# A change to a kernel

A Trainium2 kernel in raw Bass. Each change is traced through the code before it is run; then its result is given, and at the end why.

## The inputs

From the reference program:

~~~python
D_MODEL = 1024
BATCH = 1
SEQ = 256
DEPTH = 2
GRID_W = 64
CTX_LEN = 256
EPS = 1e-6
N_MOD = 9
DN_HEADS = 4
DN_HEAD_DIM = 128
DN_WIDTH = DN_HEADS * DN_HEAD_DIM
CONV_WIDTH = 3
DN_CHUNK = 64
DIFF_HEADS = 4
DIFF_QK_DIM = 64
DIFF_V_DIM = 2 * DIFF_QK_DIM
DIFF_WIDTH = DIFF_HEADS * DIFF_V_DIM
Q_BLOCK = 128
ROPE_BASE = 10000.0
RET_HEADS = 8
RET_KEY_DIM = D_MODEL // RET_HEADS
RET_VALUE_DIM = 2 * RET_KEY_DIM
RET_V_WIDTH = RET_HEADS * RET_VALUE_DIM
RET_CHUNK = 64
D_FF = 2816
N_AB_LAYERS = (DEPTH + 1) // 2
N_RET_LAYERS = DEPTH // 2
AB_SIZES = [DN_WIDTH] * 4 + [2 * DN_HEADS] * 2 + [DIFF_WIDTH] * 3
AB_IN = sum(AB_SIZES)
RET_SIZES = [RET_HEADS * RET_KEY_DIM] * 2 + [RET_V_WIDTH] * 2
RET_IN = sum(RET_SIZES)
kernel_name = "hybrid_deltanet_diffattn_retention_macaron_dit"
F32 = jnp.float32
~~~

The reference program's inputs, by name, type and shape:

~~~text
x: float32 [1, 256, 1024]
c: float32 [1, 1024]
ctx: float32 [1, 256, 1024]
c_ctx: float32 [1024]
ada_w: float32 [2, 1024, 9216]
ada_b: float32 [2, 9216]
norm_w: float32 [2, 3, 1024]
final_norm_w: float32 [1024]
ffn_w_in: float32 [2, 2, 1024, 5632]
ffn_w_out: float32 [2, 2, 2816, 1024]
ab_w_in: float32 [1, 1024, 3600]
ab_conv_w: float32 [1, 3, 1536]
dn_A_log: float32 [1, 2, 4]
dn_dt_bias: float32 [1, 2, 4]
dn_norm_w: float32 [1, 128]
diff_lambda: float32 [1, 4, 64]
diff_subln_w: float32 [1, 128]
ab_w_out: float32 [1, 1024, 1024]
ret_w_in: float32 [1, 1024, 6144]
ret_decay_logit: float32 [1, 2, 8]
ret_w_out: float32 [1, 2048, 1024]
~~~

## The kernel

This version passes the check below. Parts that the changes do not touch are left out, as marked.

~~~python
import math
import numpy as np
import concourse.bass as bass
from concourse import mybir
F32 = mybir.dt.float32
F32R = mybir.dt.float32r
BF16 = mybir.dt.bfloat16
ALU = mybir.AluOpType
ACT = mybir.ActivationFunctionType
AX = mybir.AxisListType
P = 128
D = 1024
KD = D // P
SEQ = 256
T = 2 * SEQ
NT = T // P
# ... lines 17 to 19 left out
DNH, DFH, RH = 4, 4, 8
# ... lines 21 to 23 left out
CTX, LAT = slice(0, SEQ), slice(SEQ, T)
NEG = -1.0e30
LEVELS = 7
C_ID, C_ONE, C_TRIF, C_TRIB, C_CUTF, C_CUTB, C_ROTD, C_ROTR = range(8)
C_COSD, C_SIND = 8 * P, 8 * P + SEQ
NCONST = 8 * P + 2 * SEQ
def constants():
# ... lines 31 to 46 left out
    inv = f32(10000.0) ** (-np.arange(0, axis, 2, dtype=f32) / f32(axis))
    tok = np.arange(SEQ)
    row, col = (tok // 64).astype(f32), (tok % 64).astype(f32)
    ang = np.zeros((P, SEQ), f32)
    for p in range(P):
# ... lines 52 to 63 stand in the diff
    ret = [np.asarray(t, f32).reshape(2, P, SEQ).transpose(1, 0, 2).reshape(P, 2 * SEQ) for t in tables]
    invr = f32(10000.0) ** (-np.linspace(0.0, 1.0, 64, dtype=f32))
    angr = np.concatenate([invr, invr])[:, None] * tok[None, :].astype(f32)
    ret = np.concatenate(ret + [np.cos(angr), np.sin(angr)], axis=1).astype(f32)
    return const.astype(f32), levels, ret
class Tally:
    def __init__(self, sem):
        self.sem, self.n, self.i, self.k = sem, 0, 0, 0
    def inc(self, instruction, by=1):
        instruction.then_inc(self.sem, by)
        self.n += by
# ... lines 75 to 77 left out
        self.i, self.k, self.at = i, k, self.n
    def wait_by(self, eng):
        eng.wait_ge(self.sem, self.now())
# ... lines 81 to 84 left out
def stages(names):
    return {name: n + 1 for n, name in enumerate(names)}
def build(nc, a):
    sems = {}
    def sem(name):
        if name not in sems:
            sems[name] = nc.alloc_semaphore(name)
        return sems[name]
# ... lines 93 to 95 left out
    def put(name, shape, dt=F32, at=None):
        size = int(np.prod(shape[1:])) * (2 if dt == BF16 else 4)
        if at is None:
            at = cursor[0]
            cursor[0] += (size + 31) // 32 * 32
            assert cursor[0] <= end, (name, cursor[0], end)
        return nc.alloc_sbuf_tensor_at(name, shape, dt, offset=at), at
    x, _ = put("x", [P, KD, T])
    h_hi, at_h = put("h_hi", [P, KD, T], F32R)
    h_lo, _ = put("h_lo", [P, KD, T], F32R)
# ... lines 106 to 112 left out
    silu_c, _ = put("silu_c", [P, 2, D])
    ada_product, _ = put("ada_product", [P, D], BF16)
    at_r = cursor[0]
    cursor[0] += 72 * 1024
    sil, at_sil = put("sil", [P, 2, T])
    prod, at_prod = put("prod", [P, 2, T])
    const, _ = put("const", [P, NCONST])
    mcol, _ = put("mcol", [P, 2, NADA])
    mbias, _ = put("mbias", [P, NADA])
    norm_g, _ = put("norm_g", [P, 7, KD])
    mod, _ = put("mod", [P, 6, 3, 2, KD])
    mod_tmp, _ = put("mod_tmp", [P, 2, KD])
    conv_w, _ = put("conv_w", [P, 12, 3])
    vecs, _ = put("vecs", [P, 8])
    gate_in, _ = put("gate_in", [P, 2, 32])
    small, _ = put("small", [P, 512])
    hid_hi, _ = put("hid_hi", [P, FA, T], F32R, at=at_r)
    hid_lo, _ = put("hid_lo", [P, FA, T], F32R, at=at_r + FA * T * 4)
    ada0, _ = put("ada0", [P, KD, D], at=at_r)
    c_cols = small[:, 440:440 + 2 * KD]
    KB = 1024
    dn, _ = put("dn", [P, 4, DNH, T], at=at_r)
    df, _ = put("df", [P, 3 * DFH, T], at=at_r + 32 * KB)
    df_v, _ = put("df_v", [P, NT, DFH, P], at=at_r + 56 * KB)
    df_o, _ = put("df_o", [P, NT, DFH, P], at=at_r + 64 * KB)
# ... lines 138 to 151 stand in the diff
    df_sq, _ = put("df_sq", [P, NT * DFH, P], at=at_r)
    y_df, _ = put("y_df", [P, DFH, T], at=at_h + 24 * KB)
    rq, _ = put("rq", [P, RH, SEQ], at=at_r)
    rk, _ = put("rk", [P, RH, T], at=at_r + 8 * KB)
    rv, _ = put("rv", [P, NT, 2 * D], at=at_r + 24 * KB)
    rg, _ = put("rg", [P, 16, SEQ], at=at_r + 56 * KB)
    ry_hi, _ = put("ry_hi", [P, 16, SEQ], F32R, at=at_r + 56 * KB)
    ry_lo, _ = put("ry_lo", [P, 16, SEQ], F32R, at=at_r + 8 * KB)
    rc, _ = put("rc", [P, 12 * SEQ], at=at_ada)
# ... lines 161 to 164 left out
    r_square, _ = put("r_square", [P, 2 * SEQ], at=at_h + 28 * KB)
    ps = nc.alloc_psum_tensor("ps", [P, 8, 512], F32)
    NRM = 4
    def c_(i):
        return const[:, i * P:(i + 1) * P]
    ident, ones = c_(C_ID), c_(C_ONE)
    def over(ap, n):
        return ap.unsqueeze(1).to_broadcast([P, n, ap.shape[1]])
    def spread(ap, n):
        return ap.unsqueeze(2).to_broadcast([P, ap.shape[1], n])
    runs = []
    def run(name, n, elems, source):
        s0 = sum(r[2] for r in runs)
# ... lines 178 to 203 left out
    R = {r[0]: r for r in runs}
    STEPS = sum(r[2] for r in runs)
    ELEMS = [r[3] for r in runs for _ in range(r[2])]
    def walk(eng, name, body, tallies=(), skip=0):
        _, s0, n, _, _ = R[name]
# ... lines 209 to 254 left out
        for part, nf in (("a", FA), ("b", FB)):
# ... lines 256 to 258 left out
    ADA_SHIFT = KD
    ADA_START = 2 * KD
    c_loaded, x_loaded = sem("c_loaded"), sem("x_loaded")
    ada0_ready, ada0_done = [sem(f"ada0_ready{k}") for k in range(KD)], sem("ada0_done")
    def sp_program(sp):
# ... lines 264 to 267 left out
        sp.dma_start(const[:], a["const"]).then_inc(x_loaded, 16)
# ... lines 269 to 277 left out
        for name, s0, n, elems, source in runs:
# ... lines 279 to 283 left out
            first = 0
            if s0 == 0:
                load(0, 0, 0, wait=False)
                load(1, 1, 1, wait=False)
                first = 2
# ... lines 289 to 302 left out
    def pool_program(pool):
        def tile(t, slot, wait=True):
            if wait:
                pool.wait_ge(ada_dot, 2 * t - 2)
            index = t if isinstance(t, int) and t < ADA_SHIFT else t - ADA_START + ADA_SHIFT
# ... lines 308 to 310 left out
            tile(t, t % 2, wait=t >= 2)
        for t in range(2):
            pool.wait_ge(ada_dot, 2 * (ADA_SHIFT - 1 + t))
            tile(ADA_START + t, t, wait=False)
# ... lines 315 to 321 stand in the diff
        pool_retention(pool)
    def split_hi(act, s, slot, elems):
        act.wait_ge(raw_ready[slot], 8 * (s - slot) + 16)
        if not (isinstance(s, int) and s < 2):
            act.wait_ge(step_done, s - 1)
        act.activation(w_hi[slot][:, 0:elems], w_raw[slot][:, 0:elems], ACT.Copy).then_inc(hi_ready, 1)
    def act_up(act, name, cols):
        n = cols.stop - cols.start
        def body(s, slot, r, ahead):
# ... lines 331 to 335 left out
            act.activation(hid_hi[:, bass.ds(r, 1), cols].rearrange("p a n -> p (a n)"), prod[:, slot, 0:n],
                           ACT.Copy).then_inc(hidden_hi, 1)
# ... lines 338 to 357 left out
    warm_root, _ = put("warm_root", [P, 1])
    warmed = sem("warmed")
    def act_down_norm(act, name, norm, cols):
        s0 = R[name][1]
# ... lines 362 to 369 left out
    def act_root(act, norm, t0, scale):
        k = norms.index(norm)
        act.wait_ge(ssq_done, sums_before(norm) + (KD if norm == "n00" else 1))
        act.activation(norm_columns(norm, t0, 0), ps[:, NRM, t0:NT], ACT.Sqrt, bias=vecs[:, 2:3],
                       scale=scale).then_inc(root_done, 1)
# ... lines 375 to 442 left out
    order_v = Tally(sem("vector_order"))
# ... lines 444 to 477 left out
        total = streams[-1][1].stop - streams[0][1].start
# ... lines 479 to 507 left out
        order_v.inc(dve.scalar_tensor_tensor(out=mod[:, k, 0], in0=mod_tmp[:], scalar=1.0,
                                             in1=over(norm_g[:, k, :], 2), op0=ALU.add, op1=ALU.mult))
# ... lines 510 to 520 left out
        first = 320 + 16 * norms.index(norm) + at
# ... lines 522 to 621 left out
    def products(pe, out, slot, off, nk, rhs_hi, rhs_lo, first=True, last=True):
# ... lines 623 to 653 left out
        s0 = R[name][1]
# ... lines 655 to 675 left out
    def pe_rstd(pe, norm, t0):
        pe.wait_ge(inverse_done, norms.index(norm) + 1)
        inverse = norm_columns(norm, 0, 8)
# ... lines 679 to 683 left out
        for part, nf in (("a", FA), ("b", FB)):
# ... lines 685 to 688 left out
    def tensor_program(pe):
# ... lines 690 to 694 left out
        for k in range(KD):
            pe.wait_ge(ada0_ready[k], 16)
            for n in range(KD):
                mm = pe.matmul(ps[:, 5, 2 * n:2 * n + 2], ada0[:, k, n * P:(n + 1) * P],
                               c_cols[:, 2 * k:2 * k + 2], start=k == 0 and n == 0, stop=k == KD - 1,
                               skip_group_check=True)
# ... lines 701 to 709 left out
        pe_down(pe, "about", KD, lambda k: h_hi[:, k, :], lambda k: h_lo[:, k, :], ALL, norm="n02",
                ready=about_ready)
# ... lines 712 to 717 left out
        pe_down(pe, "retout", 16, lambda k: ry_hi[:, k, :], lambda k: ry_lo[:, k, :], LAT, norm="n12", t0=2,
                ready=lambda k: pe.wait_ge(r_lo, k // 2 + 1))
# ... lines 720 to 724 left out
    S_Z_END = R["about"][1]
    ab_turned, ab_placed = sem("ab_turned"), sem("ab_placed")
    gates, _ = put("gates", [P, 12, 32])
    ab_tok, G_Y, G_ABS, G_EXP, G_S, G_S2, G_POLY, G_OUT = (gates[:, n, :] for n in range(8))
    log_decay, beta, g_tmp = gates[:, 8, :], gates[:, 9, :], gates[:, 10, :]
# ... lines 730 to 737 stand in the diff
    at_mixed = [put(f"at_mixed{i}", [P, T], at=at_r + (8 + 2 * i) * KB)[0] for i in range(2)]
    at_turned = [put(f"at_turned{i}", [P, T], at=at_r + (12 + 2 * i) * KB)[0] for i in range(2)]
    abs_ready, exp_ready = sem("abs_ready"), sem("exp_ready")
# ... lines 741 to 760 left out
        order_v.inc(dve.scalar_tensor_tensor(out=p, in0=p, scalar=1.0, in1=s, op0=ALU.add, op1=ALU.mult))
        order_v.inc(dve.tensor_scalar(ab, y, 0.0, None, ALU.max))
        order_v.wait_by(dve)
        order_v.inc(dve.scalar_tensor_tensor(out=out, in0=p, scalar=2.0, in1=ab, op0=ALU.mult, op1=ALU.add))
        order_v.wait_by(dve)
    def act_softplus(act, n, use):
        act.wait_ge(abs_ready, use)
        act.activation(G_EXP[:, 0:n], G_ABS[:, 0:n], ACT.Exp, scale=-1.0).then_inc(exp_ready, 1)
# ... lines 769 to 816 left out
        for kt in range(nk // P):
# ... lines 818 to 824 left out
        for kt in range(nk // P):
# ... lines 826 to 903 left out
    conv_center, conv_out = sem("conv_center"), sem("conv_out")
    gate_exp, gates_ready = sem("gate_exp"), sem("gates_ready")
# ... lines 906 to 908 left out
    k_tok_done, v_tok_done = sem("k_tok_done"), sem("v_tok_done")
    k_back, k_feat_done = sem("k_back"), sem("k_feat_done")
# ... lines 911 to 1001 left out
    df_turned, df_placed = sem("df_turned"), sem("df_placed")
# ... lines 1003 to 1027 left out
    def act_turn_df(act):
        for t in range(NT):
            act.wait_ge(df_turned, t + 1)
            act.activation(y_df[:, :, t * P:(t + 1) * P], ps[:, (7, 4)[t % 2], :].rearrange("p (h d) -> p h d", h=4),
                           ACT.Copy, scale=vecs[:, 1:2]).then_inc(df_placed, 1)
    def pe_qk_sums(pe):
        pe.wait_ge(qk_squared, 1)
        for w in range(2):
            for t in range(NT):
                for h in range(DNH):
                    col = 16 * w + 4 * t + h
# ... lines 1039 to 1041 left out
    def pe_turn_kv(pe):
        pe.wait_ge(acc_free, S_Z_END + 2)
        pe.wait_ge(qk_inverse, 1)
        for t in range(NT):
            tt = slice(t * P, (t + 1) * P)
            if t >= 2:
                pe.wait_ge(k_tok_done, t - 1)
                pe.wait_ge(v_tok_done, t - 1)
# ... lines 1050 to 1058 left out
    def pe_turn_back(pe, t):
        pe.wait_ge(k_tok_done, t + 1)
        if t >= 2:
            pe.wait_ge(k_feat_done, t - 1)
# ... lines 1063 to 1065 left out
    def act_turn_kv(act):
        act_turn_df(act)
        act.dma_start(levels[:], a["levels"]).then_inc(levels_ready, 16)
        for t in range(NT + 1):
            if t < NT:
                act.wait_ge(v_turned_dn, t + 1)
                act.activation(v_tok[:, t].rearrange("p h d -> p (h d)"), ps[:, 2 + t % 2, :], ACT.Copy) \
                   .then_inc(v_tok_done, 1)
            if t:
                act.wait_ge(k_back, t)
                act.activation(dn[:, 1, :, (t - 1) * P:t * P],
                               ps[:, 6 - t % 2, :].rearrange("p (h d) -> p h d", h=4), ACT.Copy).then_inc(k_feat_done, 1)
        act.wait_ge(acc_free, S_Z_END + 2)
        act_silu_z(act, 1)
    def dve_turn_kv(dve):
        for t in range(NT):
# ... lines 1082 to 1304 stand in the diff
    o_heads = dn_o[:].rearrange("p t h d -> p (t h) d")
    o_stat = [small[:, 112 + 16 * n:128 + 16 * n] for n in range(3)]
# ... lines 1307 to 1313 stand in the diff
        act.activation(warm_root[:], vecs[:, 2:3], ACT.Sqrt).then_inc(warmed, 1)
        deltanet_done(act)
        def split(c):
            act.activation(h_hi[:, c, :], y_chunk(c), ACT.Copy).then_inc(y_hi_done, 1)
# ... lines 1318 to 1322 left out
        act.activation(o_stat[1], o_stat[0], ACT.Sqrt, bias=vecs[:, 2:3], scale=1.0 / P).then_inc(o_rooted, 1)
# ... lines 1324 to 1328 left out
    def dve_merge(dve):
        deltanet_done(dve)
        def split(c):
            dve.wait_ge(y_hi_done, c + 1)
            dve.tensor_tensor(h_lo[:, c, :], y_chunk(c), h_hi[:, c, :].bitcast(F32), ALU.subtract).then_inc(y_lo_done, 1)
# ... lines 1334 to 1346 left out
        for half in range(2):
            hh = slice(8 * half, 8 * half + 8)
            dve.tensor_tensor(o_heads[:, hh], o_heads[:, hh], spread(o_stat[2][:, hh], P), ALU.mult).then_inc(o_scaled, 1)
# ... lines 1350 to 1418 left out
    lg, _ = put("lg", [P, 32])
    rs, _ = put("rs", [P, 2, 6])
# ... lines 1421 to 1423 left out
    r_turned, r_gated, r_hi, r_lo = (sem(f"ret_{n}") for n in ("turned", "gated", "hi", "lo"))
# ... lines 1425 to 1569 left out
        for name, out, total in (("retq", q_out, 0), ("retk", k_out, 4)):
# ... lines 1571 to 1668 left out
    const, levels, ret = constants()
# ... lines 1670 to 1705 left out
~~~

## The check

Each version is built for the chip and then run in the instruction-level simulator with its race detector on. The run must end, and the outputs must be finite and agree with the reference within bounds. A version can fail by a data race, a semaphore race, a deadlock, NaN or inf, wrong values, a read of memory that it has not written, or a refusal by the build. The simulator fills memory that was never written with NaN and refuses most reads of bytes that still belong to an earlier tile.

## Change 1, to the kernel above

~~~diff
--- before.py
+++ after.py
@@ -52,12 +52,12 @@
         q = p % 64
         ang[p] = (row if q < 32 else col) * inv[q % 16]
     const = np.concatenate([np.asarray(b, f32) for b in blocks] + [np.cos(ang), np.sin(ang)], axis=1)
-    levels = np.zeros((2, LEVELS, P, P), f32)
+    levels = np.zeros((LEVELS, P, P), f32)
     for s in range(LEVELS):
         b = 1 << s
         m = ((n // (2 * b)) == (j // (2 * b))) & ((n // b) % 2 == 1) & ((j // b) % 2 == 0)
-        levels[0, s], levels[1, s] = m, m.T
-    levels = np.ascontiguousarray(levels.transpose(2, 0, 1, 3).reshape(P, 2 * LEVELS * P))
+        levels[s] = m | m.T
+    levels = np.ascontiguousarray(levels.transpose(1, 0, 2).reshape(P, LEVELS * P))
     ii = np.arange(SEQ)[None, :].astype(f32)
     jj = np.arange(SEQ)[:, None].astype(f32)
     tables = [np.abs(ii - jj), (jj <= ii), (jj >= ii), SEQ + ii - jj, SEQ - ii + jj]
@@ -138,14 +138,29 @@
     k_tok, _ = put("k_tok", [P, NT, DNH, P], at=at_r + 32 * KB)
     v_tok, _ = put("v_tok", [P, NT, DNH, P], at=at_r + 40 * KB)
     dn_sq, _ = put("dn_sq", [P, 2, DNH, T], at=at_r + 48 * KB)
-    gram_t, delta_t, sys_t, cut_t, inv_n, inv_t, xbuf, v_new, state, k_stage = ([None, None] for _ in range(10))
-    spots = [at_r + 48 * KB + 2 * KB * i for i in range(8)] + [at_h + 2 * KB * i for i in range(12)]
+    decay, coup, cut, xb, nrm, trn, turned, k_decay, eg, q_eg = ([None, None] for _ in range(10))
+    state, v_new, resid = ([None, None] for _ in range(3))
+    spots = [at_r + (48 + 2 * i) * KB for i in range(8)] + [at_h + 2 * KB * i for i in range(12)]
+    for c in range(2):
+        s0 = spots[10 * c:10 * c + 10]
+        decay[c], _ = put(f"decay{c}", [P, 2, DNH, P], at=s0[0])
+        nrm[c], _ = put(f"inv{c}", [P, 2, DNH, P], at=s0[2])
+        k_decay[c], _ = put(f"k_decay{c}", [P, 2, DNH, P], at=s0[2])
+        trn[c], _ = put(f"inv_t{c}", [P, 2, DNH, P], at=s0[4])
+        coup[c], _ = put(f"coup{c}", [P, DNH, P], at=s0[6])
+        cut[c], _ = put(f"cut{c}", [P, DNH, P], at=s0[7])
+        xb[c], _ = put(f"xbuf{c}", [P, DNH, P], at=s0[8])
+        turned[c], _ = put(f"turned{c}", [P, DNH, P], at=s0[9])
+        eg[c], _ = put(f"grown{c}", [P, 2, DNH, P], at=at_ring + (0, 16)[c] * KB + 4 * KB)
+        q_eg[c], _ = put(f"q_grown{c}", [P, 2, DNH, P], at=(at_sil, at_prod)[c])
     for d in range(2):
-        for buf, name in ((delta_t, "decay_t"), (gram_t, "qk_t"), (sys_t, "sys_t"), (cut_t, "cut_t"),
-                          (inv_n, "inv"), (inv_t, "inv_t"), (xbuf, "xbuf"), (v_new, "v_new"),
-                          (state, "state"), (k_stage, "k_stage")):
-            buf[d], _ = put(f"{name}{d}", [P, DNH, P], at=spots.pop(0))
-    levels, _ = put("levels", [P, 2 * LEVELS * P], at=at_r + 64 * KB)
+        state[d], _ = put(f"state{d}", [P, DNH, P], at=at_ring - 16 * KB + (4 + 2 * d) * KB)
+        v_new[d], _ = put(f"v_new{d}", [P, DNH, P], at=at_ring - 8 * KB + (4 + 2 * d) * KB)
+        resid[d], _ = put(f"resid{d}", [P, DNH, P], at=at_ring + 8 * KB + (4 + 2 * d) * KB)
+    levels, _ = put("levels", [P, LEVELS * P], at=at_r + 64 * KB)
+    g_sums, _ = put("g_sums", [P, 3, 32], at=at_r + 68 * KB)
+    g_rest, _ = put("g_rest", [P, 2, 32], at=at_r + 68 * KB + 512)
+    g_exps, _ = put("g_exps", [P, 2, 32], at=at_r + 69 * KB)
     dn_o, _ = put("dn_o", [P, NT, DNH, P], at=at_r + 16 * KB)
     y_dn, _ = put("y_dn", [P, DNH, T], at=at_r)
     o_sq, _ = put("o_sq", [P, NT * DNH, P], at=at_r + 8 * KB)
@@ -315,7 +330,6 @@
         with pool.Fori(0, (ADA_BEFORE_DN - ADA_START - 2) // 2) as i:
             for b in range(2):
                 tile(ADA_START + 2 + 2 * i + b, b)
-        pool_deltanet(pool)
         with pool.Fori(0, (NADA - ADA_BEFORE_DN) // 2) as i:
             for b in range(2):
                 tile(ADA_BEFORE_DN + 2 * i + b, b)
@@ -730,8 +744,6 @@
     ab_raw, _ = put("ab_raw", [P, NT, 16])
     qk_inv = small[:, 460:492].rearrange("p (w t h) -> p w t h", w=2, t=NT)
     qk_root = small[:, 16:48].rearrange("p (w t h) -> p w t h", w=2, t=NT)
-    dsm, _ = put("dsm", [P, 2, 6, 4])
-    la_stage, _ = put("la_stage", [P, 2, 4])
     attn_s, _ = put("attn_s", [P, 6])
     attn_n, _ = put("attn_n", [P, 2, 12])
     at_probs = [put(f"at_probs{i}", [P, 2, T], at=at_r + 4 * KB * i)[0] for i in range(2)]
@@ -1082,223 +1094,309 @@
             dve.wait_ge(k_turned, t + 1)
             dve.tensor_tensor(k_tok[:, t], ps[:, t % 2, :].rearrange("p (h d) -> p h d", h=4),
                               spread(qk_inv[:, 1, t, :], P), ALU.mult).then_inc(k_tok_done, 1)
-        for d in range(2):
-            dve.memset(state[d][:], 0.0).then_inc(dn_dve[d], 1)
-    inverse = [f"{n}{l}" for l in range(1, LEVELS) for n in ("X", "TU")]
-    PE_ST = stages(["G", "KK", "QK", "X0"] + inverse + ["W", "V", "O", "S"])
-    ACT_ST = stages(["GC", "EG", "EL", "EC", "DEC", "DC"] + [f"X{l}" for l in range(1, LEVELS)] + ["WN"])
-    dve_stages = (["CUT", "DSUB", "SYS", "M0", "U0", "T0", "M1"]
-                  + [f"{n}{l + 1 if n == 'M' else l}" for l in range(1, LEVELS - 1) for n in ("M", "T", "U")]
-                  + ["KEG", "QE", "KDEC", "U6", "VN", "OUT", "ST"])
-    dve_stages.insert(dve_stages.index("U1") + 1, "QKM")
-    DVE_COUNT = len(dve_stages)
-    DVE_ST = stages(["START"] + dve_stages)
-    dn_pe = [sem(f"dn_products{d}") for d in range(2)]
-    dn_act = [sem(f"dn_scalar{d}") for d in range(2)]
-    dn_dve = [sem(f"dn_vector{d}") for d in range(2)]
-    staged = [sem(f"dn_staged{d}") for d in range(2)]
+    INV_PE = stages(["G", "KK", "QK", "X0"] + [f"{n}{l}" for l in range(1, LEVELS - 1) for n in "XCT"]
+                    + [f"X{LEVELS - 1}", f"T{LEVELS - 1}"])
+    INV_ACT = stages(["EG", "DEC", "FILL"] + [f"{n}{l}" for l in range(1, LEVELS) for n in "QX"])
+    INV_DVE = stages(["ARG", "SYS", "M0", "N0", "T0", "M1"]
+                     + ["M2", "N1", "T1", "GRAM", "M3", "N2", "T2", "QE", "M4", "N3", "T3", "KE",
+                        "M5", "N4", "T4", "M6", "N5", "T5", "T6", "KD"])
+    RUNS = [(s, b) for s in range(2) for b in range(2)]
+    def first(s, b):
+        return s == 0 and b == 0
+    def last(s, b):
+        return s == 1 and b == 1
+    ST_PE = stages([f"{n}{s}{b}" for s, b in RUNS for n in ("KS", "V", "O", "S")
+                    if not (n == "KS" and first(s, b)) and not (n == "S" and last(s, b))])
+    ST_DVE = stages([f"{n}{s}{b}" for s, b in RUNS for n in ("R", "VN", "OUT", "ST")
+                     if not (n == "R" and first(s, b)) and not (n == "ST" and last(s, b))
+                     and not (n == "OUT" and b == 0)])
+    iv_pe, iv_act, iv_dve = ([sem(f"dn_{n}{c}") for c in range(2)] for n in ("products", "scalar", "vector"))
+    st_pe, st_act, st_dve = ([sem(f"dn_scan_{n}{d}") for d in range(2)] for n in ("products", "scalar", "vector"))
+    g_summed, g_read, g_ready, g_grown = (sem(f"dn_g_{n}") for n in ("summed", "read", "ready", "grown"))
     CUTS, TRIS = (C_CUTF, C_CUTB), (C_TRIF, C_TRIB)
-    LAST = (P - 1, 0)
-    def need(eng, which, table, d, it, stage):
-        eng.wait_ge(which[d], it * (DVE_COUNT if table is DVE_ST else len(table)) + table[stage])
-    def chunk(d, stream, b):
-        return 2 * stream + (b if d == 0 else 1 - b)
+    def inv(eng, which, table, c, s, stage):
+        eng.wait_ge(which[c], s * len(table) + table[stage])
+    def scan(eng, which, table, d, stage):
+        eng.wait_ge(which[d], table[stage])
+    def chunk(d, s, b):
+        return 2 * s + (b if d == 0 else 1 - b)
     def heads(buf):
         return buf[:].rearrange("p h d -> p (h d)")
-    def joined(ap, l, side):
-        return ap.rearrange("p (n s b) -> p n s b", s=2, b=1 << l)[:, :, side, :]
+    def crossed(buf, l, h=None, other=False):
+        ap, w = buf[:], 1 << l
+        dims = [[P, DNH], [2, P // 2]] if l == 0 else [[2 * w, (DNH if h is None else 1) * P // (2 * w)]]
+        dims = [list(ap.ap[0])] + dims + [[DNH * P + (-w if other else w), 2]] + ([[1, w]] if l else [])
+        return bass.AP(ap.tensor, (w if other else 0) + (0 if h is None else P * h), dims)
+    def parted(ap, l):
+        if l == 0:
+            return ap.rearrange("p (h m s) -> p h m s", h=DNH, s=2)
+        return ap.rearrange("p (m s r) -> p m s r", s=2, r=1 << l)
+    ident_parted = bass.AP(const[:].tensor, C_ID * P, [list(const[:].ap[0]), [0, DNH], [2, P // 2], [1, 2]])
+    ident_other = bass.AP(const[:].tensor, C_ID * P + 1, [list(const[:].ap[0]), [0, DNH], [2, P // 2], [-1, 2]])
     def bank(n, d):
-        return ps[:, 2 * n + d, :]
+        return ps[:, 4 * d + n, :]
     def bank4(n, d):
         return bank(n, d).rearrange("p (h d) -> p h d", h=4)
-    def pool_deltanet(pool):
-        pool.wait_ge(k_feat_done, NT)
-        pool.wait_ge(gates_ready, 1)
-        for stream in range(2):
-            for b in range(2):
-                it = 2 * stream + b
-                for d in range(2):
-                    tt = chunk(d, stream, b)
-                    if it:
-                        need(pool, dn_pe, PE_ST, d, it - 1, "QK")
-                    pool.tensor_copy(k_stage[d][:], dn[:, 1, :, bass.ds(tt * P, P)]).then_inc(staged[d], 1)
-                    pool.tensor_copy(la_stage[:, d, :], log_decay[:, bass.ds(tt * 8 + 4 * d, 4)]).then_inc(staged[d], 1)
+    def both(ap):
+        return ap.unsqueeze(1).to_broadcast([P, 2, DNH, P])
+    def gate4(buf, tt, d):
+        return buf[:, tt * 8 + 4 * d:tt * 8 + 4 * d + 4]
+    def gate8(buf, tt):
+        return buf[:, tt * 8:tt * 8 + 8].rearrange("p (d h) -> p d h", d=2).unsqueeze(3).to_broadcast([P, 2, DNH, P])
     def pe_deltanet(pe):
+        pe.wait_ge(df_placed, NT)
+        pe.wait_ge(gates_ready, 1)
+        for n, m in enumerate((C_TRIF, C_TRIB, C_ONE)):
+            mm = pe.matmul(ps[:, 7, n * 32:(n + 1) * 32], c_(m), log_decay, start=True, stop=True)
+        mm.then_inc(g_summed, 1)
         pe.wait_ge(qk_inverse, 1)
         pe.wait_ge(k_feat_done, NT)
-        with pe.Fori(0, 2) as stream:
+        pe.wait_ge(k_tok_done, NT)
+        pe.wait_ge(v_tok_done, NT)
+        for s in range(2):
+            pe_invert(pe, s)
             for b in range(2):
-                it = 2 * stream + b
+                pe_scan(pe, s, b)
+    def pe_invert(pe, s):
+        for c in range(2):
+            tt = 2 * s + c
+            if s == 1:
                 for d in range(2):
-                    pe.wait_ge(staged[d], 2 * it + 2)
+                    scan(pe, st_dve, ST_DVE, d, "OUT01")
+                    scan(pe, st_dve, ST_DVE, d, "ST01")
+            for d in range(2):
+                for h in range(DNH):
+                    col = tt * 8 + 4 * d + h
+                    mm = pe.matmul(bank(d, c)[:, h * P:(h + 1) * P], log_decay[:, col:col + 1].to_broadcast([P, P]),
+                                   c_(TRIS[d]), start=True, stop=True)
+            mm.then_inc(iv_pe[c], 1)
+            k = [dn[:, 1, h, tt * P:(tt + 1) * P] for h in range(DNH)]
+            for h in range(DNH):
+                mm = pe.matmul(bank(2, c)[:, h * P:(h + 1) * P], k[h], k[h], start=True, stop=True)
+            mm.then_inc(iv_pe[c], 1)
+            if c == 1 and s == 0:
+                pe.wait_ge(g_read, 1)
+            for h in range(DNH):
+                mm = pe.matmul(bank(3, c)[:, h * P:(h + 1) * P], k[h], dn[:, 0, h, tt * P:(tt + 1) * P],
+                               start=True, stop=True)
+            mm.then_inc(iv_pe[c], 1)
+        for c in range(2):
+            inv(pe, iv_act, INV_ACT, c, s, "EG")
+            inv(pe, iv_dve, INV_DVE, c, s, "M0")
+            for h in range(DNH):
+                mm = pe.transpose(bank(0, c)[:, h * P:(h + 1) * P], cut[c][:, h, :], ident)
+            mm.then_inc(iv_pe[c], 1)
+        for l in range(1, LEVELS):
+            for c in range(2):
+                inv(pe, iv_act, INV_ACT, c, s, "FILL")
+                inv(pe, iv_dve, INV_DVE, c, s, f"N{l - 1}")
+                inv(pe, iv_dve, INV_DVE, c, s, f"M{l}")
+                for h in range(DNH):
+                    mm = pe.matmul(bank(0, c)[:, h * P:(h + 1) * P], cut[c][:, h, :], crossed(nrm[c], l, h),
+                                   start=True, stop=True)
+                mm.then_inc(iv_pe[c], 1)
+            for c in range(2):
+                inv(pe, iv_act, INV_ACT, c, s, f"X{l}")
+                if l < LEVELS - 1:
                     for h in range(DNH):
-                        pe.matmul(bank(0, d)[:, h * P:(h + 1) * P], la_stage[:, d, h:h + 1].to_broadcast([P, P]),
-                                  c_(TRIS[d]), start=True, stop=True)
-                    pe.matmul(bank(1, d)[:, 0:4], c_(TRIS[d]), la_stage[:, d, :], start=True, stop=True) \
-                      .then_inc(dn_pe[d], 1)
-                for d in range(2):
-                    need(pe, dn_dve, DVE_ST, d, it, "START")
-                    for h in range(DNH):
-                        mm = pe.matmul(bank(2, d)[:, h * P:(h + 1) * P], k_stage[d][:, h, :], k_stage[d][:, h, :],
+                        mm = pe.matmul(bank(1, c)[:, h * P:(h + 1) * P], turned[c][:, h, :], xb[c][:, h, :],
                                        start=True, stop=True)
-                    mm.then_inc(dn_pe[d], 1)
-                    for h in range(DNH):
-                        mm = pe.matmul(bank(3, d)[:, h * P:(h + 1) * P], k_stage[d][:, h, :],
-                                       dn[:, 0, h, bass.ds(chunk(d, stream, b) * P, P)], start=True, stop=True)
-                    mm.then_inc(dn_pe[d], 1)
-                for l in range(LEVELS):
+                    mm.then_inc(iv_pe[c], 1)
+                for h in range(DNH):
+                    mm = pe.matmul(bank(2, c)[:, h * P:(h + 1) * P], xb[c][:, h, :], turned[c][:, h, :],
+                                   start=True, stop=True)
+                mm.then_inc(iv_pe[c], 1)
+    def pe_scan(pe, s, b):
+        step = f"{s}{b}"
+        before = f"{(2 * s + b - 1) // 2}{(b + 1) % 2}"
+        if b == 0:
+            for c in range(2):
+                inv(pe, iv_dve, INV_DVE, c, s, "T6")
+        if not first(s, b):
+            for d in range(2):
+                c = chunk(d, s, b) % 2
+                scan(pe, st_dve, ST_DVE, d, "ST" + before)
+                inv(pe, iv_dve, INV_DVE, c, s, "KE")
+                for h in range(DNH):
+                    mm = pe.matmul(bank(0, d)[:, h * P:(h + 1) * P], eg[c][:, d, h, :], state[d][:, h, :],
+                                   start=True, stop=True)
+                mm.then_inc(st_pe[d], 1)
+            for d in range(2):
+                c = chunk(d, s, b) % 2
+                if b == 1:
+                    scan(pe, st_act, ST_ACT, d, f"OUT{s}0")
+                else:
+                    scan(pe, st_dve, ST_DVE, d, "OUT" + before)
+                for h in range(DNH):
+                    pe.matmul(bank(2, d)[:, h * P:(h + 1) * P], q_eg[c][:, d, h, :], state[d][:, h, :],
+                              start=h == 0, stop=False, skip_group_check=True)
+        for d in range(2):
+            tt = chunk(d, s, b)
+            if not first(s, b):
+                scan(pe, st_dve, ST_DVE, d, "R" + step)
+            for h in range(DNH):
+                r = v_tok[:, tt, h, :] if first(s, b) else resid[d][:, h, :]
+                mm = pe.matmul(bank(1, d)[:, h * P:(h + 1) * P], trn[tt % 2][:, 1 - d, h, :], r, start=True, stop=True)
+            mm.then_inc(st_pe[d], 1)
+        for d in range(2):
+            c = chunk(d, s, b) % 2
+            scan(pe, st_dve, ST_DVE, d, "VN" + step)
+            for h in range(DNH):
+                mm = pe.matmul(bank(2, d)[:, h * P:(h + 1) * P], decay[c][:, d, h, :], v_new[d][:, h, :],
+                               start=first(s, b), stop=True, skip_group_check=True)
+            mm.then_inc(st_pe[d], 1)
+            if not last(s, b):
+                inv(pe, iv_dve, INV_DVE, c, s, "KD")
+                for h in range(DNH):
+                    mm = pe.matmul(bank(3, d)[:, h * P:(h + 1) * P], k_decay[c][:, d, h, :], v_new[d][:, h, :],
+                                   start=True, stop=True)
+                mm.then_inc(st_pe[d], 1)
+    ST_ACT = stages(["OUT00", "OUT10"])
+    def act_deltanet(act):
+        act.wait_ge(g_ready, 1)
+        act.activation(g_exps[:], g_rest[:], ACT.Exp).then_inc(g_grown, 1)
+        for s in range(2):
+            for c in range(2):
+                if s == 1:
                     for d in range(2):
-                        need(pe, dn_dve, DVE_ST, d, it, "M0" if l == 0 else "M1" if l == 1 else f"U{l - 1}")
-                        for h in range(DNH):
-                            out = bank(0, d)[:, h * P:(h + 1) * P]
-                            if l == 0:
-                                mm = pe.transpose(out, cut_t[d][:, h, :], ident)
-                            else:
-                                mm = pe.matmul(out, cut_t[d][:, h, :], inv_n[d][:, h, :], start=True, stop=True)
-                        mm.then_inc(dn_pe[d], 1)
-                    for d in range(2):
-                        if l == 0:
-                            continue
-                        need(pe, dn_act, ACT_ST, d, it, f"X{l}")
-                        for h in range(DNH):
-                            if l < LEVELS - 1:
-                                pe.matmul(joined(bank4(1, d)[:, h], l, d), inv_t[d][:, h, :],
-                                          joined(xbuf[d][:, h], l, d), start=True, stop=True)
-                            mm = pe.matmul(joined(bank4(2, d)[:, h], l, 1 - d), xbuf[d][:, h, :],
-                                           joined(inv_t[d][:, h], l, 1 - d), start=True, stop=True)
-                        mm.then_inc(dn_pe[d], 1)
-                for d in range(2):
-                    need(pe, dn_dve, DVE_ST, d, it, "U6")
-                    for h in range(DNH):
-                        mm = pe.matmul(bank(0, d)[:, h * P:(h + 1) * P], inv_n[d][:, h, :], inv_t[d][:, h, :],
-                                       start=True, stop=True)
-                    mm.then_inc(dn_pe[d], 1)
-                for d in range(2):
-                    tt = chunk(d, stream, b)
-                    need(pe, dn_act, ACT_ST, d, it, "WN")
-                    for h in range(DNH):
-                        out = bank(1, d)[:, h * P:(h + 1) * P]
-                        pe.matmul(out, inv_t[d][:, h, :], v_tok[:, bass.ds(tt, 1), h, :].rearrange("p a d -> p (a d)"),
-                                  start=True, stop=False)
-                        mm = pe.matmul(out, xbuf[d][:, h, :], state[d][:, h, :], start=False, stop=True)
-                    mm.then_inc(dn_pe[d], 1)
-                for d in range(2):
-                    need(pe, dn_dve, DVE_ST, d, it, "VN")
-                    for h in range(DNH):
-                        out = bank(2, d)[:, h * P:(h + 1) * P]
-                        pe.matmul(out, cut_t[d][:, h, :], state[d][:, h, :], start=True, stop=False)
-                        mm = pe.matmul(out, gram_t[d][:, h, :], v_new[d][:, h, :], start=False, stop=True)
-                    mm.then_inc(dn_pe[d], 1)
-                    for h in range(DNH):
-                        mm = pe.matmul(bank(3, d)[:, h * P:(h + 1) * P], sys_t[d][:, h, :], v_new[d][:, h, :],
-                                       start=True, stop=True)
-                    mm.then_inc(dn_pe[d], 1)
-    def act_deltanet(act):
-        with act.Fori(0, 2) as stream:
-            for b in range(2):
-                it = 2 * stream + b
-                for d in range(2):
-                    s = dsm[:, d]
-                    need(act, dn_pe, PE_ST, d, it, "G")
-                    need(act, dn_dve, DVE_ST, d, it, "START")
-                    act.activation(s[:, 0], bank(1, d)[:, 0:4], ACT.Copy).then_inc(dn_act[d], 1)
-                    act.activation(heads(v_new[d]), bank(0, d), ACT.Exp).then_inc(dn_act[d], 1)
-                    act.activation(s[:, 4], bank4(0, d)[:, :, LAST[d]], ACT.Exp).then_inc(dn_act[d], 1)
-                    need(act, dn_act, ACT_ST, d, it, "GC")
-                    act.activation(s[:, 1], s[:, 0], ACT.Exp).then_inc(dn_act[d], 1)
-                for d in range(2):
-                    s = dsm[:, d]
-                    need(act, dn_dve, DVE_ST, d, it, "CUT")
-                    act.activation(heads(delta_t[d]), heads(delta_t[d]), ACT.Exp).then_inc(dn_act[d], 1)
-                    need(act, dn_dve, DVE_ST, d, it, "DSUB")
-                    act.activation(s[:, 3], s[:, 2], ACT.Exp).then_inc(dn_act[d], 1)
-                for l in range(1, LEVELS):
-                    for d in range(2):
-                        need(act, dn_pe, PE_ST, d, it, f"X{l}")
-                        act.activation(heads(xbuf[d]), bank(0, d), ACT.Copy).then_inc(dn_act[d], 1)
-                for d in range(2):
-                    need(act, dn_pe, PE_ST, d, it, "W")
-                    act.activation(heads(xbuf[d]), bank(0, d), ACT.Copy, scale=-1.0).then_inc(dn_act[d], 1)
+                        scan(act, st_pe, ST_PE, d, "S01")
+                inv(act, iv_pe, INV_PE, c, s, "G")
+                act.activation(eg[c][:].rearrange("p d h n -> p (d h n)"),
+                               ps[:, 4 * c:4 * c + 2, :].rearrange("p b n -> p (b n)"), ACT.Exp).then_inc(iv_act[c], 1)
+            for c in range(2):
+                inv(act, iv_dve, INV_DVE, c, s, "ARG")
+                flat = decay[c][:].rearrange("p d h n -> p (d h n)")
+                act.activation(flat, flat, ACT.Exp).then_inc(iv_act[c], 1)
+            for c in range(2):
+                act.activation(crossed(nrm[c], 0, other=True), ident_other, ACT.Copy)
+                act.activation(crossed(trn[c], 0, other=True), ident_other, ACT.Copy).then_inc(iv_act[c], 1)
+            for l in range(1, LEVELS):
+                for c in range(2):
+                    inv(act, iv_dve, INV_DVE, c, s, f"T{l - 1}")
+                    if l == 1:
+                        inv(act, iv_act, INV_ACT, c, s, "FILL")
+                    act.activation(parted(heads(turned[c]), l), crossed(trn[c], l), ACT.Copy).then_inc(iv_act[c], 1)
+                for c in range(2):
+                    inv(act, iv_pe, INV_PE, c, s, f"X{l}")
+                    act.activation(heads(xb[c]), bank(0, c), ACT.Copy).then_inc(iv_act[c], 1)
+            for d in range(2):
+                scan(act, st_pe, ST_PE, d, f"O{s}0")
+                act.activation(dn_o[:, chunk(d, s, 0)].rearrange("p h d -> p (h d)"), bank(2, d), ACT.Copy) \
+                   .then_inc(st_act[d], 1)
     def dve_deltanet(dve):
         dve.wait_ge(levels_ready, 16)
-        with dve.Fori(0, 2) as stream:
+        dve.wait_ge(g_summed, 1)
+        dve.tensor_copy(g_sums[:], ps[:, 7, 0:96].rearrange("p (w n) -> p w n", w=3)).then_inc(g_read, 1)
+        dve.wait_ge(g_read, 1)
+        for d in range(2):
+            rest, g, total = (ap.rearrange("p (t d h) -> p t d h", t=NT, d=2)[:, :, d, :]
+                              for ap in (g_rest[:, 0], g_sums[:, d], g_sums[:, 2]))
+            dve.tensor_tensor(rest, total, g, ALU.subtract)
+        dve.tensor_copy(g_rest[:, 1], g_sums[:, 2]).then_inc(g_ready, 1)
+        dve.wait_ge(conv_out, 8)
+        for s in range(2):
+            dve_invert(dve, s)
             for b in range(2):
-                it = 2 * stream + b
-                def beta_of(d, h):
-                    return beta[:, bass.ds(chunk(d, stream, b) * 8 + 4 * d + h, 1)]
-                for d in range(2):
-                    s = dsm[:, d]
-                    need(dve, dn_act, ACT_ST, d, it, "EL")
+                dve_scan(dve, s, b)
+    def dve_invert(dve, s):
+        def mask(c, l):
+            dve.tensor_tensor(cut[c][:], coup[c][:], over(levels[:, l * P:(l + 1) * P], 4), ALU.mult) \
+               .then_inc(iv_dve[c], 1)
+        for c in range(2):
+            inv(dve, iv_pe, INV_PE, c, s, "G")
+            for d in range(2):
+                for h in range(DNH):
+                    col = (2 * s + c) * 8 + 4 * d + h
+                    op = dve.scalar_tensor_tensor(out=decay[c][:, d, h, :], in0=bank4(d, c)[:, h, :],
+                                                  scalar=g_sums[:, d, col:col + 1], in1=c_(CUTS[d]),
+                                                  op0=ALU.subtract, op1=ALU.min)
+            op.then_inc(iv_dve[c], 1)
+        for c in range(2):
+            tt = 2 * s + c
+            inv(dve, iv_act, INV_ACT, c, s, "DEC")
+            order_v.inc(dve.tensor_tensor(coup[c][:], decay[c][:, 1], spread(gate4(beta, tt, 1), P), ALU.mult))
+            order_v.wait_by(dve)
+            for h in range(DNH):
+                op = dve.scalar_tensor_tensor(out=coup[c][:, h, :], in0=decay[c][:, 0, h, :],
+                                              scalar=gate4(beta, tt, 0)[:, h:h + 1], in1=coup[c][:, h, :],
+                                              op0=ALU.mult, op1=ALU.add)
+            order_v.inc(op)
+            order_v.wait_by(dve)
+            inv(dve, iv_pe, INV_PE, c, s, "KK")
+            dve.tensor_tensor(coup[c][:], coup[c][:], bank4(2, c), ALU.mult).then_inc(iv_dve[c], 1)
+            inv(dve, iv_dve, INV_DVE, c, s, "SYS")
+            mask(c, 0)
+        for c in range(2):
+            inv(dve, iv_pe, INV_PE, c, s, "X0")
+            dve.tensor_tensor(crossed(nrm[c], 0), ident_parted, parted(bank(0, c), 0), ALU.subtract).then_inc(iv_dve[c], 1)
+            inv(dve, iv_dve, INV_DVE, c, s, "M0")
+            dve.tensor_tensor(crossed(trn[c], 0), ident_parted, parted(heads(cut[c]), 0), ALU.subtract) \
+               .then_inc(iv_dve[c], 1)
+            mask(c, 1)
+        for l in range(1, LEVELS - 1):
+            for c in range(2):
+                inv(dve, iv_pe, INV_PE, c, s, f"X{l}")
+                mask(c, l + 1)
+            for c in range(2):
+                tt = 2 * s + c
+                inv(dve, iv_pe, INV_PE, c, s, f"C{l}")
+                if l > 1:
+                    inv(dve, iv_dve, INV_DVE, c, s, f"N{l - 1}")
+                else:
+                    inv(dve, iv_act, INV_ACT, c, s, "FILL")
+                    inv(dve, iv_dve, INV_DVE, c, s, "T0")
+                part = crossed(nrm[c], l)
+                dve.tensor_tensor(part, part, parted(bank(1, c), l), ALU.subtract).then_inc(iv_dve[c], 1)
+                inv(dve, iv_pe, INV_PE, c, s, f"T{l}")
+                part = crossed(trn[c], l)
+                dve.tensor_tensor(part, part, parted(bank(2, c), l), ALU.subtract).then_inc(iv_dve[c], 1)
+                if l == 1:
+                    inv(dve, iv_pe, INV_PE, c, s, "QK")
+                    dve.tensor_tensor(decay[c][:].rearrange("p d h n -> p d (h n)"),
+                                      decay[c][:].rearrange("p d h n -> p d (h n)"),
+                                      bank(3, c).unsqueeze(1).to_broadcast([P, 2, DNH * P]), ALU.mult) \
+                       .then_inc(iv_dve[c], 1)
+                if l == 2:
+                    inv(dve, iv_act, INV_ACT, c, s, "EG")
+                    dve.tensor_tensor(q_eg[c][:], both(dn[:, 0, :, tt * P:(tt + 1) * P]), eg[c][:], ALU.mult) \
+                       .then_inc(iv_dve[c], 1)
+                if l == 3:
+                    dve.tensor_tensor(eg[c][:], both(dn[:, 1, :, tt * P:(tt + 1) * P]), eg[c][:], ALU.mult) \
+                       .then_inc(iv_dve[c], 1)
+        for c in range(2):
+            inv(dve, iv_pe, INV_PE, c, s, "T6")
+            part = crossed(trn[c], LEVELS - 1)
+            dve.tensor_tensor(part, part, parted(bank(2, c), LEVELS - 1), ALU.subtract).then_inc(iv_dve[c], 1)
+        dve.wait_ge(g_grown, 1)
+        for c in range(2):
+            tt = 2 * s + c
+            dve.tensor_tensor(k_decay[c][:], both(k_tok[:, tt]), gate8(g_exps[:, 0], tt), ALU.mult).then_inc(iv_dve[c], 1)
+    def dve_scan(dve, s, b):
+        step = f"{s}{b}"
+        if not first(s, b):
+            for d in range(2):
+                scan(dve, st_pe, ST_PE, d, "KS" + step)
+                dve.tensor_tensor(resid[d][:], v_tok[:, chunk(d, s, b)], bank4(0, d), ALU.subtract).then_inc(st_dve[d], 1)
+        for d in range(2):
+            scan(dve, st_pe, ST_PE, d, "V" + step)
+            dve.tensor_tensor(v_new[d][:], bank4(1, d), spread(gate4(beta, chunk(d, s, b), d), P), ALU.mult) \
+               .then_inc(st_dve[d], 1)
+        for d in range(2):
+            tt = chunk(d, s, b)
+            if b == 1:
+                scan(dve, st_pe, ST_PE, d, "O" + step)
+                scan(dve, st_act, ST_ACT, 1 - d, f"OUT{s}0")
+                dve.tensor_tensor(dn_o[:, tt], dn_o[:, tt], bank4(2, d), ALU.add).then_inc(st_dve[d], 1)
+            if not last(s, b):
+                scan(dve, st_pe, ST_PE, d, "S" + step)
+                if first(s, b):
+                    dve.tensor_copy(state[d][:], bank4(3, d)).then_inc(st_dve[d], 1)
+                else:
                     for h in range(DNH):
-                        last = dve.scalar_tensor_tensor(out=delta_t[d][:, h, :], in0=bank4(0, d)[:, h, :],
-                                                        scalar=s[:, 0, h:h + 1], in1=c_(CUTS[d]),
-                                                        op0=ALU.subtract, op1=ALU.min)
-                    last.then_inc(dn_dve[d], 1)
-                    dve.tensor_tensor(s[:, 2], bank4(0, d)[:, :, LAST[d]], s[:, 0], ALU.subtract).then_inc(dn_dve[d], 1)
-                for d in range(2):
-                    need(dve, dn_act, ACT_ST, d, it, "DEC")
-                    need(dve, dn_pe, PE_ST, d, it, "KK")
-                    for h in range(DNH):
-                        last = dve.scalar_tensor_tensor(out=sys_t[d][:, h, :], in0=bank4(2, d)[:, h, :],
-                                                        scalar=beta_of(d, h), in1=delta_t[d][:, h, :],
-                                                        op0=ALU.mult, op1=ALU.mult)
-                    last.then_inc(dn_dve[d], 1)
-                    need(dve, dn_dve, DVE_ST, d, it, "SYS")
-                    dve_mask(dve, d, 0)
-                    need(dve, dn_dve, DVE_ST, d, it, "M0")
-                    dve.tensor_tensor(inv_t[d][:], over(ident, 4), cut_t[d][:], ALU.subtract).then_inc(dn_dve[d], 1)
-                    need(dve, dn_pe, PE_ST, d, it, "X0")
-                    dve.tensor_tensor(inv_n[d][:], over(ident, 4), bank4(0, d), ALU.subtract).then_inc(dn_dve[d], 1)
-                    need(dve, dn_dve, DVE_ST, d, it, "U0")
-                    dve_mask(dve, d, 1)
-                for l in range(1, LEVELS - 1):
-                    for d in range(2):
-                        need(dve, dn_pe, PE_ST, d, it, f"X{l}")
-                        dve_mask(dve, d, l + 1)
-                    for d in range(2):
-                        need(dve, dn_pe, PE_ST, d, it, f"TU{l}")
-                        n, t = joined(heads(inv_n[d]), l, d), joined(heads(inv_t[d]), l, 1 - d)
-                        dve.tensor_tensor(n, n, joined(bank(1, d), l, d), ALU.subtract).then_inc(dn_dve[d], 1)
-                        dve.tensor_tensor(t, t, joined(bank(2, d), l, 1 - d), ALU.subtract).then_inc(dn_dve[d], 1)
-                        if l == 1:
-                            need(dve, dn_pe, PE_ST, d, it, "QK")
-                            dve.tensor_tensor(heads(gram_t[d]), bank(3, d), heads(delta_t[d]), ALU.mult) \
-                               .then_inc(dn_dve[d], 1)
-                for d in range(2):
-                    s, tt = dsm[:, d], chunk(d, stream, b)
-                    kt = k_tok[:, bass.ds(tt, 1)].rearrange("p a h d -> p (a h) d")
-                    need(dve, dn_pe, PE_ST, d, it, "X6")
-                    need(dve, dn_act, ACT_ST, d, it, "DC")
-                    dve.tensor_tensor(inv_n[d][:], kt, spread(s[:, 1], P), ALU.mult).then_inc(dn_dve[d], 1)
-                    dve.tensor_tensor(cut_t[d][:], dn[:, 0, :, bass.ds(tt * P, P)], v_new[d][:], ALU.mult) \
-                       .then_inc(dn_dve[d], 1)
-                    dve.tensor_tensor(sys_t[d][:], kt, spread(s[:, 3], P), ALU.mult).then_inc(dn_dve[d], 1)
-                    need(dve, dn_pe, PE_ST, d, it, "TU6")
-                    t = joined(heads(inv_t[d]), LEVELS - 1, 1 - d)
-                    dve.tensor_tensor(t, t, joined(bank(2, d), LEVELS - 1, 1 - d), ALU.subtract).then_inc(dn_dve[d], 1)
-                for d in range(2):
-                    tt = chunk(d, stream, b)
-                    need(dve, dn_pe, PE_ST, d, it, "V")
-                    dve.tensor_tensor(v_new[d][:], bank4(1, d), spread(beta[:, bass.ds(tt * 8 + 4 * d, 4)], P),
-                                      ALU.mult).then_inc(dn_dve[d], 1)
-                for d in range(2):
-                    tt = chunk(d, stream, b)
-                    o = dn_o[:, bass.ds(tt, 1)].rearrange("p a h d -> p (a h) d")
-                    need(dve, dn_pe, PE_ST, d, it, "O")
-                    if b == 0:
-                        dve.tensor_copy(o, bank4(2, d)).then_inc(dn_dve[d], 1)
-                    else:
-                        need(dve, dn_dve, DVE_ST, 1 - d, it - 1, "OUT")
-                        dve.tensor_tensor(o, o, bank4(2, d), ALU.add).then_inc(dn_dve[d], 1)
-                    need(dve, dn_pe, PE_ST, d, it, "S")
-                    for h in range(DNH):
-                        last = dve.scalar_tensor_tensor(out=state[d][:, h, :], in0=state[d][:, h, :],
-                                                        scalar=dsm[:, d, 4, h:h + 1], in1=bank4(3, d)[:, h, :],
-                                                        op0=ALU.mult, op1=ALU.add)
-                    last.then_inc(dn_dve[d], 1)
-    def dve_mask(dve, d, l):
-        m = levels[:, (d * LEVELS + l) * P:(d * LEVELS + l + 1) * P]
-        dve.tensor_tensor(cut_t[d][:], sys_t[d][:], over(m, 4), ALU.mult).then_inc(dn_dve[d], 1)
+                        op = dve.scalar_tensor_tensor(out=state[d][:, h, :], in0=state[d][:, h, :],
+                                                      scalar=gate4(g_exps[:, 1], tt, d)[:, h:h + 1],
+                                                      in1=bank4(3, d)[:, h, :], op0=ALU.mult, op1=ALU.add)
+                    op.then_inc(st_dve[d], 1)
     o_squared, o_summed, o_rooted, o_scaled = (sem(f"dn_out_{n}") for n in ("squared", "summed", "rooted", "scaled"))
     o_turned, o_gated = sem("dn_out_turned"), sem("dn_out_gated")
     y_hi_done, y_lo_done = sem("y_hi_done"), sem("y_lo_done")
@@ -1307,7 +1405,8 @@
     q_scale = qk_inv[:, 0].rearrange("p t h -> p (t h)")
     def deltanet_done(eng):
         for d in range(2):
-            eng.wait_ge(dn_dve[d], 4 * DVE_COUNT + 1)
+            eng.wait_ge(st_dve[d], len(ST_DVE))
+            eng.wait_ge(st_act[d], len(ST_ACT))
     def y_chunk(c):
         return y_df[:, c, :] if c < DFH else y_dn[:, c - DFH, :]
     def act_merge(act):
~~~

### Trace

1. Hunks in order.
- `levels` becomes one symmetric mask per level, [P, 7·128].
- New SBUF layout: `decay, nrm, k_decay, trn, coup, cut, xb, turned` on `spots`; `eg, state, v_new, resid` at `at_ring` offsets; `q_eg` on `sil`/`prod`; `g_sums, g_rest, g_exps` at `at_r` + 68 to 69 KB.
- `pool_deltanet` call removed, with `staged` and its waits on `k_feat_done` and `gates_ready`.
- `dsm`, `la_stage` removed.
- PE, ACT and DVE DeltaNet programs rewritten with `iv_*`, `st_*`, `g_*`; `bank(n, d)` is now `4*d + n`; the `state` memset is gone.
- `deltanet_done` waits on `st_dve` and `st_act`.

2. Layout. For c=0, `spots[0:10]` is `at_r`+48..62 KB, then `at_h`+0 and +2. `decay0` takes 48–52, `nrm0` 52–56, `trn0` 56–60, `coup0` 60, `cut0` 62. For c=1 the range is `at_h`+4..24 KB, and `y_df` starts at +24. `levels` is 3584 B from 64 KB and ends before `g_sums` at 68 KB. These ranges are disjoint. The definition of `at_ring` is left out, so the placement of `eg`, `state`, `v_new` and `resid` cannot be summed.

3. Stage counts. PE increments G, KK, QK, X0, then X, C, T for l=1..5, then X6 and T6: 21, equal to `INV_PE`. ACT increments EG, DEC, FILL, then Q and X for each of six levels: 15. DVE increments ARG, SYS, M0, N0, T0, M1. Each level then gives M, N, T, with GRAM at l=1, QE at l=2 and KE at l=3, followed by T6 and KD. That matches `INV_DVE`. In the scan, step 00 gives VN, ST; 01 gives R, VN, OUT, ST; 10 gives R, VN, ST; 11 gives R, VN, OUT. This matches `ST_DVE`. `before` evaluates to 00, 01, 10 for steps 01, 10, 11, and the key "OUT01" exists.

4. Cycles. PE X1 needs FILL, N0 and M1. N0 needs PE X0, which needs EG and M0. M0 needs SYS, which needs DEC and KK. ACT Q1 needs DVE T0. Every need points to a stage issued earlier on its engine, so the inversion has no cycle. In the scan, `OUT{s}0` on ACT follows `O{s}0` on PE, and PE waits for it only in step b=1.

5. Gate sums in bank 7. PE waits `df_placed >= NT` and `gates_ready`, then writes columns 0:96. DVE copies them after `g_summed` and waits its own `g_read` before the subtracts. QK for c=1 writes `bank(3, 1)`, which is bank 7, behind `pe.wait_ge(g_read, 1)`. `g_ready` sits on the last DVE write, and ACT's Exp waits on it.

6. The G matmuls write `bank(0, c)` and `bank(1, c)`: banks 0 and 1 for c=0, banks 4 and 5 for c=1. Who reads them? ACT runs `inv(act, iv_pe, INV_PE, c, s, "G")` and then an Exp of `ps[:, 4 * c:4 * c + 2, :]` into `eg[c]`. DVE runs `inv(dve, iv_pe, INV_PE, c, s, "G")` and then eight `scalar_tensor_tensor` ops with `in0=bank4(d, c)[:, h, :]`. For s=0, c=0 both engines are released by `iv_pe[0] >= 1`. Is there a wait between them? In `dve_invert` DVE's first wait on ACT is "DEC", which comes after ARG, and its "EG" wait is at l=2. ACT's wait on "ARG" comes after both Exps. The removed code had `need(dve, dn_act, ACT_ST, d, it, "EL")` before its DVE read of the G bank, and no printed line replaces it. Both engines therefore read banks 0 and 1, all 128 partitions, unordered; the same holds for banks 4 and 5 and for s=1. The Trainium skill, "PSUM — Partial Sum Buffer", states that two engines on one bank and quadrant collide even when both only read, and that the readers mostly get wrong data. This missing order is present on every schedule.

7. Reuse of banks 0 and 1. The X0 transpose waits EG and M0, and M0 follows ARG, so both readers are finished. C1 on bank 1 comes later on PE. X1 overwrites bank 0, which DVE read at N0, and PE waits for N0 first; for l of 2 and more X_l overwrites bank 0, which ACT read at X_{l-1}; PE waited for that stage before C_{l-1}. T_l overwrites bank 2 after ACT's X_l, which follows Q_l, which waits DVE `T{l - 1}`. These reuses are ordered.

8. FILL against N0 and T0. `crossed(buf, 0)` writes element (d=0, even) and (d=1, odd). With `other=True`, offset 1 and step 511 give (d=0, odd) and (d=1, even). The elements are disjoint and together cover the buffer, so no NaN is left. In FILL the first activation carries no increment and relies on the second. For s=1, FILL overwrites `k_decay` and `trn`, whose last readers are V01 and S01; ACT waited `"S01"` for both d at the top of s=1. The later steps (512, 2w, w) stay inside the 1024-element row.

9. `k_decay` aliases `nrm`. KD writes after DVE's wait on PE T6, and the last PE read of `nrm` is X6, which is earlier in program order. GRAM rewrites `decay`, whose DVE readers are behind `order_v` waits. KE rewrites `eg` after QE read it on the same engine, with N3 and T3 in between. The `order_v.inc(op)` and `wait_by` pair precedes the SYS multiply.

10. Accumulation in bank 2 or 6. For steps after the first, the `q_eg` matmul has `start=h == 0`, which clears the bank's bits. h=1..3 overwrite their own columns, and the O matmuls with `start=False` add. No other start touches that bank in between. For step 00, `start=True` is set per head with nothing accumulated. The results are as intended.

11. Scan banks. V00 writes bank 1 after T6 of both c, which follows N5. S00 writes bank 3 after GRAM. KS waits `"ST" + before`, which follows the previous R where there is one. The `dn_o` add at b=1 for chunk tt waits `st_act[1 - d]`: d=0, b=1 is chunk 2s+1, which ACT wrote for d=1, b=0. `state` is first written by the copy at step 00, and its first read is KS01 behind ST00, so the removed memset is not needed. ACT's copy of `bank(2, d)` and DVE's reads of banks 1 and 3 use different banks.

12. Aliases with other phases. `q_eg` overwrites `sil`/`prod`, and `eg` is written by ACT without the `conv_out` wait that DVE has. The lines that last use those bytes and the weight ring are left out, so this is not decided here.

13. Weighing. The counts, cycles, first writes and accumulation flags all close. The fault that remains is step 6: ScalarE and VectorE read PSUM banks 0 and 1 after the same increment with nothing between them, and the guarding wait was removed. It is met at the first inversion, before any scan result. The undecided aliases of step 12 rank below it and would also be data races. The forecast is a PSUM bank conflict reported as a data race.

Verdict before the run: it fails with a data race (chance of passing: 30 in 100).

### Result

The version failed with a data race.

~~~text
PsumBankConflict: PSUM bank conflict (core 0): DVE READ(ps) and the earlier Activation READ(ps) both use PSUM bank 0, partitions 0-31, and nothing orders them: the earlier instruction is Activation instruction #279 and engine DVE is only synchronized with Activation instructions through #277.
Prior Instruction I-1771 : ACT Activation wait:S[dn_products0]>=1 out=[dt.float32@grown0_91_set:[[1024, 128], [1, 1024]]] in=[dt.float32@ps_set:[[4096, 128], [1, 1024]], 0, 1, 0] func=ActivationFunctionType.Exp  update:S[dn_scalar0]++1
Current Instruction I-4973 : DVE TensorScalarPtr wait:S[dn_products0]>=1 out=[dt.float32@decay0_83_set:[[1024, 128], [1, 128]]] in=[dt.float32@ps_set:[[4096, 128], [1, 128]], dt.float32@g_sums_110_set:[[96, 128], [1, 1]], dt.float32@const_63_set+512:[[1536, 128], [1, 128]]] op0=AluOpType.subtract reverse0=False op1=AluOpType.min reverse1=False apply_transpose=False is_tensor_scalar_addr=False is_scalar_tensor_tensor=True is_tensor_tensor_scan=False negate_second_output=False 
~~~

## Trying a fix

Step 6 found this fault: the message's `I-1771` is ACT's Exp of bank 0 into `grown0`, `I-4973` is DVE's `ARG` read into `decay0`, and both wait only for `dn_products0` at 1. The `ARG` read must wait for `EG`, which itself follows `G`, for each chunk and stream.

~~~diff
--- before.py
+++ after.py
@@ -1304,5 +1304,5 @@
                .then_inc(iv_dve[c], 1)
         for c in range(2):
-            inv(dve, iv_pe, INV_PE, c, s, "G")
+            inv(dve, iv_act, INV_ACT, c, s, "EG")
             for d in range(2):
                 for h in range(DNH):
~~~

`EG` completes after ACT has read both banks, and ACT waited for `G`, so DVE is ordered behind the matmuls as well. The one line covers banks 0, 1, 4 and 5 in both streams. No count changes, and `EG` needs PE's `G`, earlier scan work and `g_ready`, which DVE issues before `ARG`, so no cycle arises. A hidden second fault remains possible: the `sil`, `prod` and ring aliases rest on left-out lines, and DVE rewrites `cut` without waiting for its own `T0` read. Chance of passing: 66 in 100.

The patched version failed with a data race.

~~~text
RaceCondition: Single-core race (core 0)
WRITE(cut0_88) without proper synchronization with prior op READ(cut0_88) which is DVE instruction #534, but this WRITE is only synchronized with DVE instructions through #531.
Prior Instruction I-5017 : DVE TensorTensor wait:S[dn_vector0]>=3 out=[dt.float32@inv_t0_86_set:[[1024, 128], [2, 256], [513, 2]]] in=[dt.float32@const_63_set:[[1536, 128], [0, 4], [1, 128]], dt.float32@cut0_88_set:[[512, 128], [1, 512]]] op=AluOpType.subtract  update:S[dn_vector0]++1
Current Instruction I-5018 : DVE TensorTensor out=[dt.float32@cut0_88_set:[[512, 128], [1, 512]]] in=[dt.float32@coup0_87_set:[[512, 128], [1, 512]], dt.float32@levels_109_set+128:[[896, 128], [0, 4], [1, 128]]] op=AluOpType.mult  update:S[dn_vector0]++1
~~~

### A second try, on top of the first

The first cause held and that fault is gone; another one it hid now shows. `T0` (`I-5017`, writing `inv_t0`) reads `cut0`, and `mask(c, 1)` (`I-5018`) overwrites `cut0`. The only own-engine wait before them is `M0`, count 3 of `dn_vector0`, while the read is DVE instruction #534 and the write is ordered through #531. The rewrite dropped the removed code's `U0` wait before its mask 1. The mask must wait for `T0`. The same slip stands at `KE`: it overwrites `eg`, which `QE` reads. For c=1 the preceding PE stages reach back only to `T2`, count 13, and `QE` is 14. Later masks follow `X{l}`, which PE issues after `M{l}`; `GRAM` follows `order_v`; `KD` follows `X6` through `T6`. Only these two places need a wait.

~~~diff
--- before.py
+++ after.py
@@ -1333,4 +1333,5 @@
             dve.tensor_tensor(crossed(trn[c], 0), ident_parted, parted(heads(cut[c]), 0), ALU.subtract) \
                .then_inc(iv_dve[c], 1)
+            inv(dve, iv_dve, INV_DVE, c, s, "T0")
             mask(c, 1)
         for l in range(1, LEVELS - 1):
@@ -1362,4 +1363,5 @@
                        .then_inc(iv_dve[c], 1)
                 if l == 3:
+                    inv(dve, iv_dve, INV_DVE, c, s, "QE")
                     dve.tensor_tensor(eg[c][:], both(dn[:, 1, :, tt * P:(tt + 1) * P]), eg[c][:], ALU.mult) \
                        .then_inc(iv_dve[c], 1)
~~~

Both waits name stages that DVE has already issued, so they cannot deadlock, and no count changes. `T0` completes after its read of `cut`, and `QE` after its read of `eg`, for both chunks and both streams. The printed `state`, `resid`, `v_new` and `trn` rewrites are ordered through PE or ACT. What remains is a third hidden fault: an alias with a left-out phase, the weight ring or `sil` and `prod`, or the removed Pool pacing. Chance of passing: 71 in 100.

The patched version passed the check.

The run confirms that the three waits together satisfy the check; the `QE` wait was not tested alone, and the version was not run on a chip. The patch cures the bank conflict and gives up the overlap of each chunk's `ARG` reads with ACT's Exp. Try 2's "The only own-engine wait before them is `M0`" is false: the preceding c loop also waits `SYS` and `order_v`. For c=0 the `QE` wait adds nothing, since `X3` of c=1 already reaches past `QE`. The `T0` and `QE` waits meet the check's rule for two VectorE instructions; no run shows that a chip would go wrong without them.

## Why change 1 failed

The deciding rule comes from the Trainium skill, "PSUM — Partial Sum Buffer": two engines on one bank and quadrant collide, reads against reads included. In the earlier passing kernel `need(dve, dn_act, ACT_ST, d, it, "EL")` ordered these readers.

The second fault has its own rule: the check does not take queue order on VectorE as proof that an earlier instruction has finished reading, so a rewrite of bytes that it reads needs a wait that reaches that read, directly or through another engine, or an explicit drain between the two. In the earlier kernel `need(dve, dn_dve, DVE_ST, d, it, "U0")` stood before mask 1 and covered the read of `cut_t`.

On a chip the bank overlap would raise `PSUM_COLLISION` with status 1004 and mostly return wrong data to the readers (not run).

The trace in hindsight. Step 6 decided the first failure, and the runs bear it out. Step 8 misquotes the later steps of `crossed`: for l of 1 and more the code gives 2w, 512 + w (512 - w with `other=True`) and 1, not 512, 2w and w. Its conclusion stands, since the last element is 1023. The counts of step 3 hold on recount: 4+15+2 = 21 for PE, 3+12 = 15 for ACT, 6+20 = 26 for DVE.

Steps 2 and 12 rested on left-out lines (`at_ring`, the last users of `sil`/`prod`). The patched version keeps those placements, and ACT still writes `eg` without the `conv_out` wait; the check raises no fault with either.

The trace did not examine the pair that failed next, the read of `cut` by `T0` and its rewrite by `mask(c, 1)`. Step 9 closed the `KE` rewrite of `eg` on intervening VectorE instructions rather than on a wait. For c=1 no printed wait reaches `QE`, but no run reached that place without the added wait, so that fault was read from the code and not shown. Step 13 is therefore false in calling step 6 the fault that remains, since the pair on `cut` was a second one.

To carry over. When a change releases ScalarE and VectorE from the same TensorE increment, list the PSUM banks and quadrants each reads or writes next. Where both touch the same bank and quadrant, find an order between the two accesses, by a direct wait or through another engine, since two readers also collide. Check this first where a rewrite drops a cross-engine wait that stood before a PSUM read. Then, for this check, do the same within VectorE: for each buffer that it reads and later overwrites, find the wait that reaches the read, directly or through another engine, or an explicit drain between the two, since the check does not accept other instructions in between as an order.
